# A change to a kernel

A Trainium2 kernel in raw Bass. Each change is traced through the code before it is run; then its result is given, and at the end why.

## The inputs

From the reference program:

~~~python
D_MODEL = 1024
BATCH = 1
SEQ = 512
DEPTH = 2
N_MIXERS = 2
N_LAYERS_A = (DEPTH + 1) // 2
N_LAYERS_B = DEPTH // 2
EPS = 1e-6
N_MOD = 6
MLA_HEADS = 16
Q_LORA = 512
KV_LORA = 256
QK_NOPE = 64
QK_ROPE = 32
V_HEAD = 64
ROPE_THETA = 10000.0
Q_BLOCK = 128
MASK_VALUE = -1e30
GDN_HEADS = 8
GDN_DK = 128
GDN_DV = 128
CONV_K = 4
CHUNK = 64
D_FF = 2816
N_EXPERTS = 8
TOP_K = 2
D_FF_EXPERT = 1408
MLA_IN = Q_LORA + KV_LORA + QK_ROPE
GDN_QKV = 2 * GDN_HEADS * GDN_DK + GDN_HEADS * GDN_DV
GDN_IN = GDN_QKV + GDN_HEADS * GDN_DV + 2 * GDN_HEADS
DEPTH_2 = 1
HEAD_DIM = 64
N_BRANCHES = 4
BRANCH_WIDTH = 256
RWKV_HEADS = 4
RWKV_WIDTH = RWKV_HEADS * HEAD_DIM
RWKV_DECAY_RANK = 64
RWKV_ICL_RANK = 64
RWKV_GATE_RANK = 128
RWKV_DECAY_SCALE = 0.606531
RWKV_LN_EPS = 64e-5
RWKV_COLS = 3 * RWKV_WIDTH + RWKV_DECAY_RANK + RWKV_ICL_RANK + RWKV_GATE_RANK
DIL_PATTERNS = ((128, 1), (512, 4), (2048, 16))
DIL_GROUPS = 3
DIL_HEADS_PER_GROUP = 4
DIL_QKV = DIL_HEADS * HEAD_DIM
def setup_inputs(seed=0):
    out = dict(first_inputs(seed))
    for name, value in second_inputs(seed + 1).items():
        if name != "x":
            out[name + "_2"] = value
    return out
def setup_inputs(seed=0):
    import zlib
    import numpy as np
    out = dict(_drawn_inputs(seed))
    spreads = {}
    factors = {'mla_q_norm': 6.69}
    for name, (base, spread) in spreads.items():
        noise = np.random.default_rng([zlib.crc32(name.encode()), seed]).standard_normal(out[name].shape)
        drawn = base * np.exp(spread * noise) if base else spread * noise
        out[name] = __import__('jax').numpy.asarray(drawn.astype(out[name].dtype))
    for name, factor in factors.items():
        out[name] = (out[name] * factor).astype(out[name].dtype)
    return out
~~~

## The kernel

This version passes the check below. Parts that the changes do not touch are left out, as marked.

~~~python
import math
from contextlib import ExitStack
import numpy as np
import concourse.bass as bass
from concourse import mybir
F32 = mybir.dt.float32
F32R = mybir.dt.float32r
I32 = mybir.dt.int32
ALU = mybir.AluOpType
ACT = mybir.ActivationFunctionType
AX = mybir.AxisListType.X
S = 512
P = 128
NEG = -1e30
FE = 1408
# ... lines 16 to 20 left out
def pieces(K, M):
    out, off = [], 0
    KB, MB = K // P, M // P
    for m0 in range(0, MB, 2):
        mw = min(2, MB - m0)
        step = -(-KB // -(-KB // 8))
        for k0 in range(0, KB, step):
            kc = min(step, KB - k0)
# ... lines 29 to 34 left out
    for _, k0, kc, m0, mw in pieces(K, M):
# ... lines 36 to 48 left out
def tables():
# ... lines 50 to 52 left out
    sl = slopes(12).reshape(3, 4)
    for g, (win, d) in enumerate(DIL):
        ok = (rel >= 0) & (rel % d == 0) & (rel <= win)
        for h in range(4):
            out.append(np.where(ok, -sl[g, h] * rel * 64.0 ** 0.5, NEG))
    for h in range(4):
        out.append(np.where(rel >= 0, -slopes(4)[h] * rel * 32.0 ** 0.5, NEG))
    return np.ascontiguousarray(np.stack(out).astype(np.float32))
# ... lines 61 to 68 stand in the diff
    c["blk64"] = same * 1.0
    for s in (1, 2, 4, 8, 16, 32, 64):
        c[f"lev{s}"] = -1.0 * ((i // (2 * s) == j // (2 * s)) & ((i // s) % 2 == 1) & ((j // s) % 2 == 0))
    c["mneg"] = np.where(j <= i, 0.0, NEG)
    c["up_s"] = ((j < i) & same) * 1.0
# ... lines 74 to 85 stand in the diff
    c["rank"] = np.broadcast_to(8.0 - np.arange(8), (P, 8))
    c["io8"] = np.broadcast_to(np.arange(8), (P, 8))
    c["lim"] = np.broadcast_to(128 * np.array(FEW), (P, 8))
# ... lines 89 to 95 stand in the diff
       ("lam", 128), ("sub", 64), ("dw", 62), ("dwb", 2), ("clg", 2), ("clb", 2)]
def params(a):
# ... lines 98 to 120 left out
    return np.concatenate([v[n].reshape(P, w) for n, w in PRM], axis=1)
def weights(a):
# ... lines 123 to 138 left out
    for e in range(2):
        sl = slice(e * FE, (e + 1) * FE)
# ... lines 141 to 158 left out
    for e in range(2):
        sl = slice(e * FE, (e + 1) * FE)
# ... lines 161 to 174 left out
for _g in range(8):
    WSHAPE[f"wk{_g}"] = (256, 128)
for _l, _n in ((0, 2), (1, 8), (2, 2)):
    for _e in range(_n):
# ... lines 179 to 184 stand in the diff
GT, EQ = ALU.is_gt, ALU.is_equal
def stream():
    out = []
    cond = [("ada0", n, True) for n in range(24)] + [("ada1", n, True) for n in range(24)]
    def w(name, ids):
        out.extend((name, n, False) for n in ids)
    def c(n):
# ... lines 192 to 198 stand in the diff
        if 1 < g < 7:
            c(1)
        w(f"wk{g}", [0])
# ... lines 202 to 239 left out
class Sem:
    def __init__(self, nc, name, known, core):
        self.h, self.name, self.core = nc.alloc_semaphore("s_" + name), name, core
        self.n, self.at, self.known, self.joined = 0, {}, known.get(name), 0
    def up(self, *events, by=1):
        self.n += by
        for e in events:
            self.at[(self.core.side, e) if self.core.side else e] = self.n
        return self.h, by
# ... lines 249 to 254 left out
        if not self.core.side and (1, event) in self.at:
# ... lines 256 to 262 left out
    def has(self, event):
        return self.find(event) is not None
    def now(self):
        return self, self.n
class Seq:
    def __init__(self, eng):
        self.do, self.seen = eng, {}
    def wait_ge(self, *marks):
        for sem, value in marks:
            if value > self.seen.get(sem.name, 0):
                self.do.wait_ge(sem.h, value)
                self.seen[sem.name] = value
def tt(e, out, x, y, op):
    return e.do.tensor_tensor(out, x, y, op)
# ... lines 277 to 280 left out
def act(e, out, x, f, **kw):
    return e.do.activation(out, x, f, **kw)
def free(use):
    return "free", use
class Space:
    pass
class Norm:
    def __init__(self, key, src, n, rs, gain, shift, dst, ring, src_ok, rs_ok, gain_ok=(), dst_ok=(), ring_ok=()):
        self.key, self.src, self.n, self.rs, self.gain, self.shift, self.dst, self.ring = key, src, n, rs, gain, shift, dst, ring
        self.src_ok, self.rs_ok, self.gain_ok, self.dst_ok, self.ring_ok = src_ok, rs_ok, gain_ok, dst_ok, ring_ok
class Core:
    def __init__(self, nc, d, items=None, stop=99):
        self.nc, self.d, self.stop = nc, d, stop
        self.known = items or {}
        self.p, self.a, self.v, self.g, self.s = Seq(nc.tensor), Seq(nc.scalar), Seq(nc.vector), Seq(nc.gpsimd), Seq(nc.sync)
        self.sems = []
# ... lines 297 to 302 stand in the diff
        self.parts = {n: pieces(*s) for n, s in WSHAPE.items()}
        self.halves = [k for k, (_, _, raw) in enumerate(self.list) if not raw]
        self.rank = {k: r for r, k in enumerate(self.halves)}
# ... lines 306 to 312 left out
    def sem(self, name):
        s = Sem(self.nc, name, self.known, self)
        self.sems.append(s)
        return s
    def at(self, name, shape, tile, dt=F32):
        return self.nc.alloc_sbuf_tensor_at(name, shape, dt, offset=BASE_SBUF + -(-int(tile * TILE) // 32) * 32)
    def memory(self):
        nc = self.nc
        self.ps = [nc.psum_tensor(f"ps{i}", [P, 512], F32).__enter__() for i in range(8)]
        n = sum(w for _, w in PRM)
        cst = constants()
        cw = sum(v.shape[1] for v in cst.values())
        small = self.at("small", [P, 4096], 0)
        self.prm_all, self.cst_all = small[:, 0:n], small[:, n:n + cw]
        o = n + cw
        self.mod = [small[:, o + 48 * i:o + 48 * i + 48] for i in range(2)]
# ... lines 329 to 334 stand in the diff
            o += w
        self.cst, o = {}, 0
# ... lines 337 to 343 stand in the diff
        self.sq = self.at("sq", [P, 512], 44)[:, :]
        part = self.at("part", [P, 2, 256], 45)
        self.part = [part[:, i, :] for i in range(2)]
    def c(self, n):
        return self.cst[n]
    def take(self, use, at=None):
        if at is None:
            at = self.rot[self.turn % len(self.rot)]
            self.turn += 1
        before, self.prev[at], self.use[self.side, use] = self.prev[at], use, at
        marks = [s(free(before)) for s in (self.A, self.V) if s.has(free(before))] if before else []
        assert marks or not before or self.A.known is None, (use, before)
        return self.ps[at], marks
    def bank(self, use):
        at = self.side, use
        return self.ps[self.use.get(at, self.known.get("use", {}).get(at, 0))]
    def banks(self, order):
        self.rot, self.turn = list(order), 0
    def size(self, i):
        name, n, _ = self.list[i]
        _, k0, kc, m0, mw = self.parts[name][n]
        return k0, kc, m0, mw
    def sync_load(self, upto):
# ... lines 367 to 386 stand in the diff
        return self.V(("raw", i)) if self.V.has(("raw", i)) else self.P(("w", i))
# ... lines 388 to 394 stand in the diff
        _, kc, _, mw = self.size(i)
        k = (0, (kc + 1) // 2, kc)
        return slice(k[half] * mw * P, k[half + 1] * mw * P), self.rank[i] % 2
# ... lines 398 to 412 stand in the diff
            if j is not None and (j, 1) not in self.made[e] and not self.list[j][2]:
                yield from ((j, half) for half in range(2) if (j, half) not in self.made[e])
    def act_ahead(self, name, n, more=True, halves=4):
        for j, half in list(self.due("a", name, n, more))[:halves]:
            self.made["a"].add((j, half))
            self.act_split(j, half)
    def dve_ahead(self, name, n, more=True, halves=4):
        for j, half in list(self.due("v", name, n, more))[:halves]:
            self.made["v"].add((j, half))
            self.dve_split(j, half)
    def halved(self, i):
        _, kc, _, mw = self.size(i)
        b = self.rank[i] % 2
        hi, lo = (t[:, b, 0:kc * mw * P].rearrange("p (k m) -> p k m", k=kc) for t in (self.wh, self.wl))
        return hi, lo, lambda kk: self.V(("lo", i, int(kk >= (kc + 1) // 2)))
    def pe_gemm(self, key, name, ids, X, ok, at=(None, None), lead=1):
        p = self.p
        Xh, Xl = X
        KB = WSHAPE[name][0] // P
        got, ids = {}, list(ids)
        for first in [ids[0:lead]] + [[n] for n in ids[lead:]]:
            todo = []
            for n in first:
                i = self.place[name, n]
                k0, kc, m0, mw = self.size(i)
# ... lines 438 to 442 left out
            for step, (n, i, m, kk) in enumerate(todo):
                k0, kc, m0, mw = self.size(i)
                hi, lo, wt = self.halved(i)
# ... lines 446 to 457 left out
    def pe_gemm_tok(self, key, name, ids, X, ok):
        p = self.p
        Xh, Xl = X
        for n in ids:
            i = self.place[name, n]
            _, kc, _, mw = self.size(i)
            hi, lo, wt = self.halved(i)
            for t in range(4):
                ps, vacant = self.take((key, n, t))
                ps, s = ps[:, 0:mw * P], slice(t * P, (t + 1) * P)
                p.wait_ge(*vacant)
                for kk in range(kc):
                    p.wait_ge(wt(kk), *ok(kk))
                    self.mm(ps, Xh[:, kk, s], hi[:, kk, :], kk == 0, False)
                    self.mm(ps, Xl[:, kk, s], hi[:, kk, :], False, False)
                    z = self.mm(ps, Xh[:, kk, s], lo[:, kk, :], False, kk == kc - 1)
                z.then_inc(*self.P.up((key, n, t), *([("w", i)] if t == 3 else [])))
    def mm(self, out, lhsT, rhs, start=True, stop=True):
        return self.p.do.matmul(out, lhsT, rhs, start=start, stop=stop, skip_group_check=True)
    def tr(self, out, in_, ident=None):
        return self.p.do.transpose(out, in_, self.c("ident") if ident is None else ident)
    def dve_ada(self, i, n):
# ... lines 480 to 486 stand in the diff
        for kk in range(1, 8):
            if kk % 2 == 0:
                yield
            v.wait_ge(V.now())
            stt(v, r, w[:, kk, :], self.cond[:, kk:kk + 1], r, MUL, ADD).then_inc(*V.up(*([("raw", k), ("part", i, n)] if kk == 7 else [])))
        yield
    def pe_ada(self, i, n):
# ... lines 494 to 500 left out
        for m in range(2):
            z = self.mm(self.modbank[:, 2 * o + m:2 * o + m + 1], r[:, m * P:(m + 1) * P], self.c("ones")[:, 0:1])
        z.then_inc(*self.P.up(("ada", i, n)))
    def pe_ada_raw(self, i, n):
# ... lines 505 to 514 stand in the diff
        z.then_inc(*self.P.up(("w", k), ("ada", i, n)))
    def dve_mod(self, i, c, n=None):
# ... lines 517 to 520 left out
        tt(v, self.mod[i][:, cols], self.bank(use)[:, 0:8], self.prm[f"ab{i}"][:, cols], ADD).then_inc(*self.V.up(use, free(use)))
    def dve_gain(self, key, i, which, norm):
# ... lines 523 to 525 left out
        v.wait_ge(self.V(("mod", i, which)), self.V(("mod", i, which + 1)))
        stt(v, dst, self.mod[i][:, 8 * which + 8:8 * which + 16], 1.0, self.prm[norm], ADD, MUL).then_inc(*self.V.up((key, "gain")))
# ... lines 528 to 535 left out
    def act_rstd(self, use, D, eps, dst, event, *marks, bias=None):
        a, A = self.a, self.A
        a.wait_ge(self.P(use), *marks)
        act(a, dst, self.bank(use)[:, :], ACT.Ln, bias=self.c(eps), scale=1.0 / D).then_inc(*A.up(free(use)))
        a.wait_ge(A.now())
        kw = {} if bias is None else {"bias": bias}
        act(a, dst, dst, ACT.Exp, scale=-0.5, **kw).then_inc(*A.up(event))
    def pe_total(self, use, src, mark, ones=None, more=None):
        ps, vacant = self.take(use)
        ones = self.c("ones") if ones is None else ones
        self.p.wait_ge(mark, *vacant)
        z = self.mm(ps[:, :], ones, src, True, more is None)
        if more:
            self.p.wait_ge(more[1])
            z = self.mm(ps[:, :], ones, more[0], False, True)
        z.then_inc(*self.P.up(use))
    def ring_of(self, N, m):
        return N.ring[m % len(N.ring)], ([self.V((N.key, "l", m - len(N.ring)))] if m >= len(N.ring) else list(N.ring_ok))
    def dve_norm(self, N, after=None):
        v, V = self.v, self.V
        def low(m):
            r, _ = self.ring_of(N, m)
            h, l = (t[:, m, :] for t in N.dst)
            v.wait_ge(self.A((N.key, "h", m)), *N.dst_ok)
            if N.shift is None:
                z = tt(v, l, r, h.bitcast(F32), SUB)
            else:
                z = stt(v, l, r, N.shift[:, m:m + 1], h.bitcast(F32), ADD, SUB)
            z.then_inc(*V.up((N.key, "l", m)))
            if after:
                after(m)
        for m in range(N.n):
            r, ok = self.ring_of(N, m)
            v.wait_ge(*N.src_ok(m), *N.rs_ok, *N.gain_ok, *ok)
            stt(v, r, N.src(m), N.gain[:, m:m + 1], N.rs, MUL, MUL).then_inc(*V.up((N.key, "n", m)))
            if m:
                low(m - 1)
        low(N.n - 1)
    def act_norm(self, N, after=None):
        a, A = self.a, self.A
        for m in range(N.n):
            r, _ = self.ring_of(N, m)
            h = N.dst[0][:, m, :]
            a.wait_ge(self.V((N.key, "n", m)), *N.dst_ok)
            if N.shift is None:
                act(a, h, r, ACT.Copy).then_inc(*A.up((N.key, "h", m)))
            else:
                act(a, h, r, ACT.Identity, bias=N.shift[:, m:m + 1]).then_inc(*A.up((N.key, "h", m)))
            if after:
                after(m)
# ... lines 586 to 592 left out
    def normed(self, key):
        return lambda q: [self.V((key, "l", q))]
    def act_high(self, key, dst, n, src, *marks):
        self.a.wait_ge(*marks)
        act(self.a, dst[0][:, n, :], src, ACT.Copy).then_inc(*self.A.up((key, "h", n)))
    def dve_low(self, key, dst, n, src, *marks, done=()):
        self.v.wait_ge(self.A((key, "h", n)), *marks)
        tt(self.v, dst[1][:, n, :], src, dst[0][:, n, :].bitcast(F32), SUB).then_inc(*self.V.up((key, "l", n), *done))
    def dve_add(self, key, m, src, g, mark, done=(), i=0, which=0):
        v, V = self.v, self.V
        v.wait_ge(mark, V(("mod", i, which)), V.now())
        stt(v, self.x[:, m, :], src, g[:, m:m + 1], self.x[:, m, :], MUL, ADD).then_inc(*V.up((key, "x", m), *done))
    def dve_sum(self, key, m, ring):
        v, V = self.v, self.V
# ... lines 607 to 609 left out
        tt(v, self.sq, self.sq, ring[m % len(ring)], ADD).then_inc(*V.up((key, "t", m)))
    def act_square(self, key, m, ring, scale, *marks):
# ... lines 612 to 614 left out
        if m > len(ring):
            a.wait_ge(self.V((key, "t", m - len(ring))))
        act(a, dst, self.x[:, m, :], ACT.Square, scale=scale).then_inc(*self.A.up((key, "q", m)))
class Mla:
    def mla(self):
        L = Space()
        L.X = tuple(self.at(n, [P, 8, 512], o, F32R) for n, o in (("xhi", 46), ("xlo", 54)))
        L.XK = tuple(t[:, 4:6, :] for t in L.X)
        L.V, L.O = self.at("mlav", [P, 4, 1024], 62), self.at("mlao", [P, 4, 1024], 70)
        L.raw = L.O[:, :, :].rearrange("p a b -> p (a b)").rearrange("p (m n) -> p m n", n=512)
        L.cs = self.at("rope", [P, 2, 512], 78)
        L.q = [self.at("mlaq", [96, 4, 512], 80)[:, i, :] for i in range(1)]
        q, k = self.at("mlaqh", [96, 4, 512], 80), self.at("mlakh", [96, 4, 512], 84)
        L.q, L.k = [q[:, i, :] for i in range(4)], [k[:, i, :] for i in range(4)]
# ... lines 629 to 646 stand in the diff
        self.mla_dve(L)
        self.fence = [s.now() for s in (self.P, self.A, self.V, self.G)]
        self.x_ok = [self.V(("wo", "x", 7))]
    def mla_units(self):
# ... lines 651 to 672 stand in the diff
        units = self.mla_units()
        more = None
# ... lines 675 to 687 left out
        def values(n):
            h, i = units[n]
            ps, vacant = self.take(("o", n))
            p.wait_ge(*vacant, A(free(("t", n))), A(("v", h // 4, 3)))
            for j in range(i + 1):
                z = self.mm(ps[:, 0:64], L.pt[n % 4][:, j * P:(j + 1) * P], L.V[:, j, h * 64:h * 64 + 64], j == 0, j == i)
            z.then_inc(*P_.up(("o", n)))
        for n in range(64 + 4):
            if n % 8 == 0 and n < 56:
                more = self.mla_project(L, n // 8 + 1)
            step = more if n % 8 and n < 64 else iter(())
# ... lines 699 to 716 left out
            z.then_inc(*P_.up(("ot", m)))
        for _ in self.pe_gemm("wo", "wo", range(4), L.X, lambda q: [V(("ot", "l", q))]):
# ... lines 719 to 765 stand in the diff
            if g >= 2:
                a.wait_ge(P_(("s", 8 * (g - 2) + 7)))
            for h in range(2):
                k = (2 * g + h) % 4
                act(a, L.q[k][0:64, :], self.bank(use)[64 * h:64 * h + 64, :], ACT.Copy).then_inc(*A.up(("qe", 2 * g + h), *([free(use)] if h else [])))
        def keys(g):
            use = (("k", g), 0)
            a.wait_ge(P_(use))
            for h in range(2):
                k = (2 * g + h) % 4
                act(a, L.k[k][0:64, :], self.bank(use)[64 * h:64 * h + 64, :], ACT.Copy).then_inc(*A.up(("ke", 2 * g + h), *([free(use)] if h else [])))
# ... lines 777 to 781 left out
        for n in range(64 + 4):
            g = n // 8 + 1
            if n < 64:
                w = (units[n][1] + 1) * P
                c, sl = L.cols[n % 6], L.sl[n % 5]
                a.wait_ge(V(("nm", n)))
                act(a, sl[:, 0:w], sl[:, 0:w], ACT.Exp, bias=c[:, 5:6], scale=L.scale, accum_out=c[:, 4:5]).then_inc(*A.up(("e", n)))
# ... lines 789 to 793 left out
            if 3 <= n < 67:
# ... lines 795 to 799 left out
                act(a, L.pt[u % 4][:, 0:w], self.bank(("t", u))[:, 0:w], ACT.Copy).then_inc(*A.up(free(("t", u))))
            if n % 8 == 3 and g < 8:
                queries(g)
            if n > 3:
# ... lines 804 to 806 left out
                if u < 4:
                    a.wait_ge(V(("nk", "l", 1)))
                act(a, L.O[:, i, h * 64:h * 64 + 64], self.bank(("o", u))[:, 0:64], ACT.Copy, scale=L.cols[u % 6][:, 6:7]).then_inc(*A.up(free(("o", u))))
# ... lines 810 to 819 left out
        self.last_square = L.tmp[1], A(("wo", "q", 7))
# ... lines 821 to 827 stand in the diff
        v.wait_ge(V.now())
# ... lines 829 to 833 left out
        ts(v, turns, turns, big, None, SUB).then_inc(*V.up())
        c1 = 6.28125
# ... lines 836 to 849 left out
        ts(v, L.cs[:, 0, :], ang, -lim, None, MAX).then_inc(*V.up("angles"))
# ... lines 851 to 879 stand in the diff
                    v.wait_ge(V.now())
                    tt(v, r[0:32, :], b[0:32, :], cos[0:32, :], MUL).then_inc(*V.up())
# ... lines 882 to 892 stand in the diff
        def queries(g):
# ... lines 894 to 915 left out
        for n in range(64 + 4):
            g = n // 8 + 1
            if n < 64:
                w = (units[n][1] + 1) * P
                c, sl = L.cols[n % 6], L.sl[n % 5]
# ... lines 921 to 942 left out
        for _ in more:
# ... lines 944 to 956 left out
        L = Space()
        L.X = tuple(self.at(n, [P, 8, 512], o, F32R) for n, o in (("fxhi", 46), ("fxlo", 54)))
        L.H = tuple(self.at(n, [P, 11, 512], o, F32R) for n, o in (("fhhi", 62), ("fhlo", 73)))
        L.acc = self.at("facc", [P, 8, 512], 84)
        t = self.at("ftmp", [P, 6, 512], 92)
        L.tmp = [t[:, i, :] for i in range(6)]
        L.rs = self.at("frs", [P, 512], 98)[:, :]
        return L
    def ffn_pe(self, L, layer, between=None):
        V = self.V
# ... lines 967 to 978 left out
    def ffn_act(self, L, layer, end, between=None):
        a, A, P_, V = self.a, self.A, self.P, self.V
# ... lines 981 to 1006 left out
    def ffn_dve(self, L, layer, end, between=None):
        v, V, P_, A = self.v, self.V, self.P, self.A
# ... lines 1009 to 1040 left out
        L = self.ffn_space()
        tmp, mark = L.tmp, list(self.fence)
        L.n = Norm("n2", lambda m: self.x[:, m, :], 8, L.rs, self.gain(0, 3), self.mod[0][:, 24:32], L.X, tmp,
                   lambda m: [self.V(("wo", "x", m))], [self.A("rs2")], [self.V(("n2", "gain"))], mark, mark)
# ... lines 1045 to 1098 left out
        L = self.ffn_space2()
        mark = list(self.fence)
        L.n = Norm("n6", lambda m: self.x[:, m, :], 8, L.rs, self.prm["fpre"], None, L.X, L.tmp,
                   lambda m: [self.V(("w2", "x", m))], [self.A("rs6")], (), mark, mark)
# ... lines 1103 to 1109 left out
        L = Space()
        L.X = tuple(self.at(n, [P, 8, 512], o, F32R) for n, o in (("lxhi", 46), ("lxlo", 54)))
        L.H = tuple(self.at(n, [P, 11, 512], o, F32R) for n, o in (("lhhi", 62), ("lhlo", 73)))
        L.acc = self.at("lacc", [P, 8, 512], 84)
        t = self.at("ltmp", [P, 6, 512], 92)
        L.tmp = [t[:, i, :] for i in range(6)]
        L.rs = self.at("lrs", [P, 512], 98)[:, :]
# ... lines 1117 to 1122 left out
        a, A, V = self.a, self.A, self.V
# ... lines 1124 to 1136 left out
        v, V, A = self.v, self.V, self.A
# ... lines 1138 to 1155 left out
class Gdn:
    LEVELS = (2, 4, 8, 16, 32, 64)
    def gdn(self):
        L = Space()
        L.X = tuple(self.at(n, [P, 8, 512], o, F32R) for n, o in (("gxhi", 46), ("gxlo", 54)))
        L.qkv, L.sz = self.at("qkv", [P, 24, 512], 62), self.at("gz", [P, 8, 512], 86)
        t = self.at("gtmp", [P, 6, 512], 94)
        L.tmp = [t[:, i, :] for i in range(6)]
        pad = self.at("gpad", [P, 3, 516], 100)
        L.pad = [pad[:, i, :] for i in range(3)]
        sm = self.at("gsmall", [P, 448], 100 + 3 * 516 / 512)
        L.small = sm[:, 0:384].rearrange("p (a n) -> p a n", a=12)
        L.ba = sm[:, 384:448].rearrange("p (c n) -> p c n", c=4)
        L.sm = lambda i: L.small[:, i, :]
        L.s3 = lambda i: L.small[:, i, :].rearrange("p (c h) -> p c h", c=4)
        L.of = lambda i, h: L.s3(i)[:, :, h:h + 1].broadcast_to([P, 4, P])
        L.rs = L.tmp[0]
        mark = list(self.fence)
        L.n = Norm("n3", lambda m: self.x[:, m, :], 8, L.rs, self.gain(1, 0), self.mod[1][:, 0:8], L.X, L.tmp[1:6],
                   lambda m: [self.V(("f0", "x", m))], [self.A("rs3")], [self.V(("n3", "gain"))], mark, mark)
# ... lines 1176 to 1185 left out
        L.lane = [slots[4 * i:4 * i + 4] for i in range(4)]
        L.ak, L.at = slots[16:24], slots[24:32]
        L.state = slots[32:36]
        self.banks(range(7))
        L.rounds = self.gdn_rounds()
# ... lines 1191 to 1195 left out
        L.X = tuple(self.at(n, [P, 8, 512], o, F32R) for n, o in (("gyhi", 46), ("gylo", 54)))
# ... lines 1197 to 1204 left out
        p, P_, A = self.p, self.P, self.A
        self.pe_total("xs3", self.sq, self.V(("f0", "t", 6)), more=self.last_square)
        for _ in self.pe_gemm("gin", "gin", range(16), L.X, self.normed("n3"), lead=2):
            pass
        for _ in self.pe_gemm("gba", "gba", [0], L.X, self.normed("n3")):
            pass
        ps, vacant = self.take("bat")
# ... lines 1212 to 1215 left out
        ps, vacant = self.take("gsum")
# ... lines 1217 to 1220 left out
        a, A, P_, V = self.a, self.A, self.P, self.V
# ... lines 1222 to 1247 left out
        act(a, L.sm(2), L.sm(2), ACT.Ln, bias=1.0).then_inc(*A.up("softplus"))
# ... lines 1249 to 1254 left out
        v, V, P_, A = self.v, self.V, self.P, self.A
# ... lines 1256 to 1318 left out
    def gdn_pe(self, L):
# ... lines 1320 to 1322 left out
        tri, ident, ones = self.c("tri"), self.c("ident"), self.c("ones")
        p.wait_ge(*self.fence)
        for r, live in enumerate(L.rounds):
            for h, st in live:
# ... lines 1327 to 1395 left out
                elif st >= 17:
                    c, half = (0, 1) if st == 17 else ((st - 16) // 2, (st - 16) % 2)
# ... lines 1398 to 2058 left out
class Branches:
# ... lines 2060 to 2115 left out
    def units_pe(self, U, between=None):
# ... lines 2117 to 2123 left out
        def turn(n):
            W = U.width(n)
# ... lines 2126 to 2133 left out
        def values(n):
            vs = [x for sg in U.units[n][0] for x in sg[3]]
            ps, vacant = self.take((U.key, "o", n))
            p.wait_ge(*vacant)
            for i, x in enumerate(vs):
                o, c = i * P // 512 * 512, i * P % 512
                p.wait_ge(U.evac(n, o)[1](free((U.key, "t", n, o))))
                z = self.mm(ps[:, 0:64], U.part(n, o)[:, c:c + P], x, i == 0, i == len(vs) - 1)
                if c == 384 or i == len(vs) - 1:
                    z.then_inc(*P_.up((U.key, "v", n, o), *([(U.key, "o", n)] if i == len(vs) - 1 else [])))
# ... lines 2144 to 2255 left out
        def load(h):
            for g, tb in enumerate(D.tab[h % 2]):
                a.do.dma_start(tb, self.d["tab"][1 + 4 * g + h][:, 512 - tb.shape[1]:512]).then_inc(*self.Dd[h % 2][g].up(("tab", h, g), by=16))
# ... lines 2259 to 2506 left out
    def merge_pe(self, L, M):
        p, P_ = self.p, self.P
        p.wait_ge(*self.fence)
        for m in range(8):
            for h in range(2):
# ... lines 2512 to 2514 left out
                hi, lo, wt = self.halved(k)
# ... lines 2516 to 2585 left out
class Rwkv:
# ... lines 2587 to 2665 left out
    def rwkv_in_act(self, R):
# ... lines 2667 to 2684 left out
        for m in range(2):
# ... lines 2686 to 2699 left out
            for n in range(4):
                use = ("tm", m, n)
                a.wait_ge(P_(use))
                act(a, R.tm[:, n, :, m * P:(m + 1) * P], self.bank(use)[:, :].rearrange("p (i f) -> p i f", i=4), ACT.Copy,
                    scale=-1.0 if n == 1 else 1.0).then_inc(*A.up(free(use)))
# ... lines 2705 to 2905 left out
    def rwkv_scan_act(self, L, R):
        a, A, P_, V = self.a, self.A, self.P, self.V
        two = lambda ap: ap.rearrange("p (m f) -> p m f", m=2)
        heads = lambda ap, n: ap.rearrange("p (m n f) -> p m n f", m=2, n=2)[:, :, n, :]
# ... lines 2910 to 2930 left out
    def rwkv_scan_dve(self, L, R):
        v, V, P_, A = self.v, self.V, self.P, self.A
        two = lambda ap: ap.rearrange("p (m f) -> p m f", m=2)
        heads = lambda ap, n: ap.rearrange("p (m n f) -> p m n f", m=2, n=2)[:, :, n, :]
# ... lines 2935 to 2937 left out
        for c in range(8):
# ... lines 2939 to 2962 left out
            if c % 2:
# ... lines 2964 to 2969 left out
                tt(v, O, O, wide(mean), SUB).then_inc(*V.up(("centred", i)))
# ... lines 2971 to 2973 left out
                tt(v, O, O, wide(var), MUL).then_inc(*V.up(("normed", i)))
# ... lines 2975 to 2979 left out
    def rwkv_scan_pool(self, R):
# ... lines 2981 to 2984 left out
        for i in range(4):
            O, b = R.U[:, i, :], four(R.sn[:, i, :])
            g.wait_ge(V(("normed", i)))
            tt(g, O, O, self.prm["lng"], MUL).then_inc(*G.up())
            g.wait_ge(G.now())
            tt(g, O, O, self.prm["lnb"], ADD).then_inc(*G.up())
            tt(g, b, four(R.tm[:, 3, i, :]), wide(R.bonus[:, 4 * i:4 * i + 4]), MUL).then_inc(*G.up())
            g.wait_ge(G.now())
# ... lines 2993 to 2998 stand in the diff
        self.Dz = [self.sem(f"blank{i}") for i in range(10)]
        self.sync_load(self.place["gu1_0", 0])
        for n, phase in enumerate([self.mla, self.ffn0, self.gdn, self.moe, self.branches, self.ffn2]):
# ... lines 3002 to 3006 left out
    def end(self):
        s = self.s
        for m in range(8):
            s.wait_ge((self.V if m in (2, 5, 7) else self.G)(("f2", "x", m)) if self.stop > 5 else self.x_ok[-1], *self.x_ok)
            s.do.dma_start(self.d["out"].rearrange("(p k n) -> p k n", p=P, k=8)[:, m, :], self.x[:, m, :]).then_inc(*self.De[m].up("out", by=16))
# ... lines 3012 to 3042 left out
~~~

## The check

Each version is built for the chip and then run in the instruction-level simulator with its race detector on. The run must end, and the outputs must be finite and agree with the reference within bounds. A version can fail by a data race, a semaphore race, a deadlock, NaN or inf, wrong values, a read of memory that it has not written, or a refusal by the build. The simulator fills memory that was never written with NaN and refuses most reads of bytes that still belong to an earlier tile.

## Change 1, to the kernel above

~~~diff
--- before.py
+++ after.py
@@ -61,8 +61,14 @@
 def constants():
     i, j = np.arange(P)[None, :], np.arange(P)[:, None]
     c = {}
+    half = 16
+    inv = (np.float32(10000.0) ** (-np.arange(half, dtype=np.float32) / np.float32(half)))
+    c["ones"] = np.ones((P, P))
+    c["inv"] = np.tile(inv, 8).reshape(P, 1)
+    c["sgn"] = np.where((np.arange(P) // 16) % 2 == 0, -1.0, 1.0).reshape(P, 1)
+    c["e6"] = np.full((P, 1), 1e-6)
+    c["e5"] = np.full((P, 1), 1e-5)
     c["ident"] = np.eye(P)
-    c["ones"] = np.ones((P, P))
     c["tri"] = (j <= i) * 1.0
     same = (i // 64) == (j // 64)
     c["tri64"] = ((j <= i) & same) * 1.0
@@ -74,12 +80,6 @@
     c["up_i"] = ((j <= i) & same) * 1.0
     c["up_n"] = ((j <= i) & same) * -1.0
     c["hsel"] = np.stack([np.arange(P) < 64, np.arange(P) >= 64], axis=1) * 1.0
-    half = 16
-    inv = (np.float32(10000.0) ** (-np.arange(half, dtype=np.float32) / np.float32(half)))
-    c["inv"] = np.tile(inv, 8).reshape(P, 1)
-    c["sgn"] = np.where((np.arange(P) // 16) % 2 == 0, -1.0, 1.0).reshape(P, 1)
-    c["e6"] = np.full((P, 1), 1e-6)
-    c["e5"] = np.full((P, 1), 1e-5)
     c["e64"] = np.full((P, 1), 64e-5)
     c["tiny"] = np.full((P, 1), 1e-24)
     c["lnq"] = np.full((P, 1), -0.5 * math.log(128.0))
@@ -89,7 +89,7 @@
     c["tok"] = np.arange(P)[:, None] + P * np.arange(4)
     c["base"] = np.broadcast_to(np.array(BASE), (P, 8))
     return {k: np.asarray(v, np.float32) for k, v in c.items()}
-PRM = [("ab0", 48), ("ab1", 48), ("c", 8), ("nm0", 8), ("nm1", 8), ("nf0", 8), ("nf1", 8), ("qn", 4), ("kvn", 2),
+PRM = [("c", 8), ("ab0", 48), ("nm0", 8), ("ab1", 48), ("nm1", 8), ("nf0", 8), ("nf1", 8), ("qn", 4), ("kvn", 2),
        ("cw", 96), ("alog", 8), ("dtb", 8), ("on", 1), ("fin", 8), ("wr", 64),
        ("mpre", 8), ("mpost", 8), ("fpre", 8), ("fpost", 8), ("gb", 32), ("mu", 8), ("w0", 2), ("a0", 2),
        ("kk", 2), ("ka", 2), ("rk", 2), ("wup", 256), ("gup", 256), ("lng", 256), ("lnb", 256),
@@ -179,6 +179,7 @@
         WSHAPE[f"gu{_l}_{_e}"] = (1024, 2 * FE)
         WSHAPE[f"dn{_l}_{_e}"] = (FE, 1024)
 NST = 3
+FIRST = 8
 TILE = 2048
 BASE_SBUF = 16512
 MUL, ADD, SUB, MAX, MIN = ALU.mult, ALU.add, ALU.subtract, ALU.max, ALU.min
@@ -192,7 +193,7 @@
         for _ in range(n):
             out.append(cond.pop(0))
     c(8)
-    w("win", range(4))
+    w("win", (2, 0, 1, 3))
     w("wv", range(4))
     for g in range(8):
         w("wq", [g])
@@ -297,6 +298,7 @@
         self.side = 0
         self.P, self.A, self.V, self.G = (self.sem(n) for n in ("matmuls", "scalar", "vector", "pool"))
         self.L = [self.sem(f"load{i}") for i in range(NST)]
+        self.E = [self.sem(f"first{i}") for i in range(FIRST - NST)]
         self.pinned = None
         self.list = stream()
         self.place = {(n, i): k for k, (n, i, _) in enumerate(self.list)}
@@ -329,6 +331,7 @@
         self.col = small[:, o + 96:o + 160]
         self.cond = small[:, o + 160:o + 168]
         self.spare = small[:, o + 168:4096]
+        self.heads = [(0, PRM[0][1]), (PRM[0][1], sum(w for _, w in PRM[0:3])), (n, n + sum(v.shape[1] for v in list(cst.values())[0:5]))]
         self.prm, o = {}, 0
         for name, w in PRM:
             self.prm[name] = self.prm_all[:, o:o + w]
@@ -337,7 +340,9 @@
         for name, v in cst.items():
             self.cst[name] = self.cst_all[:, o:o + v.shape[1]]
             o += v.shape[1]
-        self.st = self.at("stage", [P, NST, 2048], 8)
+        ring = self.at("stage", [P, NST, 2048], 8)
+        early = self.at("first", [P, FIRST - NST, 2048], 62)
+        self.st = [ring[:, i, :] for i in range(NST)] + [early[:, i, :] for i in range(FIRST - NST)]
         self.wh = self.at("whi", [P, 2, 2048], 20, F32R)
         self.wl = self.at("wlo", [P, 2, 2048], 28, F32R)
         self.x = self.at("x", [P, 8, 512], 36)
@@ -367,20 +372,27 @@
         s = self.s
         while self.sent < min(upto, len(self.list)):
             i = self.sent
-            if self.stop < 9 and self.P.known and i >= NST and not (self.V.has(("lo", i - NST, 1)) or self.V.has(("raw", i - NST)) or self.P.has(("w", i - NST))):
+            k = self.prior(i)
+            if self.stop < 9 and self.P.known and k is not None and not (self.V.has(("lo", k, 1)) or self.V.has(("raw", k)) or self.P.has(("w", k))):
                 return
             self.sent += 1
             name, n, _ = self.list[i]
             off, _, kc, _, mw = self.parts[name][n]
             w = kc * mw * P
-            if i >= NST:
-                s.wait_ge(self.used(i - NST))
+            if k is not None:
+                s.wait_ge(self.used(k))
             if name[:3] in ("gu1", "dn1"):
                 src = self.d[name[:3]].rearrange("(e f) -> e f", e=8)[bass.DynSlice(self.expert[int(name[4:])], 1), off:off + P * w]
                 src = src.rearrange("e (p n) -> (e p) n", p=P)
             else:
                 src = self.d[name][off:off + P * w].rearrange("(p n) -> p n", p=P)
-            s.do.dma_start(self.st[:, i % NST, 0:w], src).then_inc(*self.L[i % NST].up(i, by=16))
+            s.do.dma_start(self.stage(i)[:, 0:w], src).then_inc(*self.load(i).up(i, by=16))
+    def prior(self, i):
+        return None if i < FIRST else i - FIRST if i < FIRST + NST else i - NST
+    def stage(self, i):
+        return self.st[i if i < FIRST else (i - FIRST) % NST]
+    def load(self, i):
+        return self.E[i - NST] if NST <= i < FIRST else self.L[(i if i < NST else i - FIRST) % NST]
     def used(self, i):
         if not self.list[i][2]:
             return self.V(("lo", i, 1))
@@ -388,7 +400,7 @@
     def raw(self, name, n):
         i = self.place[name, n]
         _, kc, _, mw = self.size(i)
-        return i, self.st[:, i % NST, 0:kc * mw * P].rearrange("p (k m) -> p k m", k=kc)
+        return i, self.stage(i)[:, 0:kc * mw * P].rearrange("p (k m) -> p k m", k=kc)
     def after(self, i):
         return next((j for j in range(i + 1, min(i + NST, len(self.list))) if not self.list[j][2]), None)
     def cut(self, i, half):
@@ -398,15 +410,15 @@
     def act_split(self, j, half):
         a = self.a
         c, b = self.cut(j, half)
-        a.wait_ge(self.L[j % NST](j))
+        a.wait_ge(self.load(j)(j))
         if self.rank[j] >= 2:
             a.wait_ge(self.P(("w", self.halves[self.rank[j] - 2])))
-        act(a, self.wh[:, b, c], self.st[:, j % NST, c], ACT.Copy).then_inc(*self.A.up(("hi", j, half)))
+        act(a, self.wh[:, b, c], self.stage(j)[:, c], ACT.Copy).then_inc(*self.A.up(("hi", j, half)))
     def dve_split(self, j, half):
         v = self.v
         c, b = self.cut(j, half)
         v.wait_ge(self.A(("hi", j, half)))
-        tt(v, self.wl[:, b, c], self.st[:, j % NST, c], self.wh[:, b, c].bitcast(F32), SUB).then_inc(*self.V.up(("lo", j, half)))
+        tt(v, self.wl[:, b, c], self.stage(j)[:, c], self.wh[:, b, c].bitcast(F32), SUB).then_inc(*self.V.up(("lo", j, half)))
     def due(self, e, name, n, more):
         i = self.place[name, n]
         for j in (i, self.after(i) if more else None):
@@ -480,7 +492,7 @@
         v, V = self.v, self.V
         k, w = self.raw(f"ada{i}", n)
         r = self.part[n % 2]
-        v.wait_ge(self.L[k % NST](k), self.A("cond"))
+        v.wait_ge(self.load(k)(k), self.A("cond"))
         if i or n > 1:
             v.wait_ge(self.P(("ada", i, n - 2) if n > 1 else ("ada", 0, 22 + n)))
         ts(v, r, w[:, 0, :], self.cond[:, 0:1], None, MUL).then_inc(*V.up())
@@ -505,10 +517,10 @@
         p = self.p
         c, o = n // 4, n % 4
         if (0, ("mod", i, c)) not in self.use:
-            self.modbank, vacant = self.take(("mod", i, c), at=7)
+            self.modbank, vacant = self.take(("mod", i, c), at=7 - c)
             p.wait_ge(*vacant)
         k, w = self.raw(f"ada{i}", n)
-        p.wait_ge(self.L[k % NST](k), self.A("cond"))
+        p.wait_ge(self.load(k)(k), self.A("cond"))
         for m in range(2):
             for kk in range(8):
                 z = self.mm(self.modbank[:, 2 * o + m:2 * o + m + 1], w[:, kk, m * P:(m + 1) * P], self.cond[:, kk:kk + 1], kk == 0, kk == 7)
@@ -629,18 +641,18 @@
         L.kr, L.tab = self.at("krope", [96, 512], 88)[:, :], self.at("tab", [P, 512], 89)[:, :]
         t, b, pt = self.at("tmp", [P, 4, 512], 90), self.at("prob", [P, 5, 512], 94), self.at("probt", [P, 4, 512], 99)
         L.tmp, L.sl, L.pt = [t[:, i, :] for i in range(4)], [b[:, i, :] for i in range(5)], [pt[:, i, :] for i in range(4)]
-        L.rs = L.sl[0]
+        L.rs, L.rq = L.sl[0], L.pt[0]
+        L.XE = tuple(self.at(n, [P, 2, 512], o, F32R) for n, o in (("xkhi", 95), ("xklo", 97)))
         L.cols = [self.spare[:, 8 * i:8 * i + 8] for i in range(6)]
         L.scale = 96.0 ** -0.5
         L.raw_ok = lambda m: self.V(("win", "raw", m))
-        pe = [self.P(("win", 6))]
         L.n1 = Norm("n1", lambda m: self.x[:, m, :], 8, L.rs, self.gain(0, 0), self.mod[0][:, 0:8], L.X, L.tmp,
                     lambda m: [self.Dx("x")], [self.A("rs1")], [self.V(("n1", "gain"))],
                     (), [self.P(("sqx", 7)), self.V("rope")])
-        L.nq = Norm("nq", lambda m: L.raw[:, m, :], 4, L.rs, self.prm["qn"], None, L.X, L.tmp,
-                    lambda m: [L.raw_ok(m)], [self.A("rsq")], (), pe, [self.V("krope"), self.P("sumk")])
-        L.nk = Norm("nk", lambda m: L.raw[:, 4 + m, :], 2, L.rs, self.prm["kvn"], None, L.XK, L.tmp,
-                    lambda m: [L.raw_ok(4 + m)], [self.A("rsk")], (), pe, [self.V(("nq", "l", 3))])
+        L.nq = Norm("nq", lambda m: L.raw[:, m, :], 4, L.rq, self.prm["qn"], None, L.X, L.tmp,
+                    lambda m: [L.raw_ok(m)], [self.A("rsq")], (), [self.P(("win", 6))], [self.V("krope"), self.P("sumq")])
+        L.nk = Norm("nk", lambda m: L.raw[:, 4 + m, :], 2, L.rs, self.prm["kvn"], None, L.XE, [L.raw[:, 6, :], L.raw[:, 7, :]],
+                    lambda m: [L.raw_ok(4 + m)], [self.A("rsk")])
         self.banks(range(7))
         self.mla_pe(L)
         self.mla_act(L)
@@ -651,22 +663,24 @@
         return [(h, i) for h in range(16) for i in range(4)]
     def mla_project(self, L, g):
         yield from self.pe_gemm(("q", g), "wq", [g], L.X, self.normed("nq"), (5, 6))
-        yield from self.pe_gemm(("k", g), f"wk{g}", [0], L.XK, self.normed("nk"), (5, 6))
+        yield from self.pe_gemm(("k", g), f"wk{g}", [0], L.XK, self.normed("nk2"), (5, 6))
     def mla_pe(self, L):
         p, P_, A, V = self.p, self.P, self.A, self.V
-        p.wait_ge(self.Dc("cst"))
+        for n in range(4):
+            self.pe_ada_raw(0, n)
+        p.wait_ge(self.Dh[2]("constants head"))
         ps, vacant = self.take("sqx")
         for m in range(8):
             p.wait_ge(A(("sqx", m)), *vacant)
-            self.mm(ps[:, :], self.c("ones"), L.tmp[2 + m % 2], m == 0, m == 7).then_inc(*P_.up(("sqx", m)))
-        p.wait_ge(self.Dp("prm"))
-        for n in (2, 0, 1, 3, 4, 6, 5, 7):
-            (self.pe_ada_raw if n in (2, 4, 6) else self.pe_ada)(0, n)
-        for _ in self.pe_gemm("win", "win", range(4), L.X, self.normed("n1")):
-            pass
+            self.mm(ps[:, :], self.c("ones"), L.tmp[2 + m % 2], m == 0, m == 7).then_inc(*P_.up(("sqx", m), *(["sqx"] if m == 7 else [])))
+            if m % 2:
+                self.pe_ada_raw(0, 4 + m // 2)
+        for step, _ in enumerate(self.pe_gemm("win", "win", (2, 0, 1, 3), L.X, self.normed("n1"))):
+            if step == 23:
+                self.pe_total("sumk", L.tmp[1], V(("win", "sum", 5)))
         self.pe_total("sumq", L.tmp[0], V(("win", "sum", 3)))
-        self.pe_total("sumk", L.tmp[1], V(("win", "sum", 5)))
-        self.pe_gemm_tok("wv", "wv", range(4), L.XK, self.normed("nk"))
+        p.wait_ge(self.Dc("cst"))
+        self.pe_gemm_tok("wv", "wv", range(4), L.XE, self.normed("nk"))
         for _ in self.mla_project(L, 0):
             pass
         self.banks(range(5))
@@ -719,47 +733,50 @@
             pass
     def mla_act(self, L):
         a, A, P_, V = self.a, self.A, self.P, self.V
+        (c0, c1), (h0, h1), (k0, k1) = self.heads
+        n, w = self.prm_all.shape[1], self.cst_all.shape[1]
+        a.do.dma_start(self.prm_all[:, c0:c1], self.d["prm"][:, c0:c1]).then_inc(*self.Dh[0].up("c", by=16))
+        a.do.dma_start(self.cst_all[:, 0:k1 - n], self.d["cst"][:, 0:k1 - n]).then_inc(*self.Dh[2].up("constants head", by=16))
         a.do.dma_start(self.sq.bitcast(I32), self.d["pos"]).then_inc(*self.Do.up("pos", by=16))
-        a.do.dma_start(self.cst_all, self.d["cst"]).then_inc(*self.Dc.up("cst", by=16))
-        a.do.dma_start(self.prm_all, self.d["prm"]).then_inc(*self.Dp.up("prm", by=16))
         a.do.dma_start(self.x[:, :, :], self.d["x"].rearrange("(p k n) -> p k n", p=P, k=8)).then_inc(*self.Dx.up("x", by=16))
+        a.do.dma_start(self.prm_all[:, h0:h1], self.d["prm"][:, h0:h1]).then_inc(*self.Dh[1].up("params head", by=16))
+        a.wait_ge(self.Dh[0]("c"))
+        act(a, self.cond, self.prm["c"], ACT.Silu).then_inc(*A.up("cond"))
+        a.do.dma_start(self.prm_all[:, h1:n], self.d["prm"][:, h1:n]).then_inc(*self.Dp.up("prm", by=16))
+        a.do.dma_start(self.cst_all[:, k1 - n:w], self.d["cst"][:, k1 - n:w]).then_inc(*self.Dc.up("cst", by=16))
         a.do.dma_start(L.tab, self.d["tab"][0]).then_inc(*self.Dt[0].up("tab", by=16))
-        a.wait_ge(self.Dc("cst"), V("angles"))
+        a.wait_ge(self.Dh[2]("constants head"), V("angles"))
         act(a, L.cs[:, :, :], L.cs[:, :, :], ACT.Sin).then_inc(*A.up("sin"))
-        a.wait_ge(self.Dp("prm"))
-        act(a, self.cond, self.prm["c"], ACT.Silu).then_inc(*A.up("cond"))
         self.pin("natural_log_exp_and_others")
         a.wait_ge(self.Dx("x"))
         for m in range(8):
             if m >= 2:
                 a.wait_ge(P_(("sqx", m - 2)))
             act(a, L.tmp[2 + m % 2], self.x[:, m, :], ACT.Square).then_inc(*A.up(("sqx", m)))
-        a.wait_ge(P_(("sqx", 7)))
-        act(a, L.rs, self.bank("sqx")[:, :], ACT.Ln, bias=self.c("e6"), scale=1.0 / 1024).then_inc(*A.up(free("sqx")))
-        a.wait_ge(A.now())
-        act(a, L.rs, L.rs, ACT.Exp, scale=-0.5).then_inc(*A.up("rs1"))
-        self.act_ahead("win", 0)
-        self.act_norm(L.n1)
-        for n in range(4):
+        self.act_rstd("sqx", 1024, "e6", L.rs, "rs1")
+        self.act_ahead("win", 2, True, 2)
+        self.act_norm(L.n1, lambda m: self.act_ahead("win", 2) if m == 0 else None)
+        for pos, n in enumerate((2, 0, 1, 3)):
             self.act_ahead("win", n)
+            if pos == 1:
+                self.act_rstd("sumk", 256, "e6", L.rs, "rsk", V(("n1", "l", 7)))
+                self.act_norm(L.nk)
             for m in range(2 * n, min(2 * n + 2, 6)):
-                r = L.tmp[(0, 2, 3, 2, 1, 2)[m]]
-                a.wait_ge(V(("win", "raw", m)))
-                if m in (0, 4):
-                    a.wait_ge(V(("n1", "l", 7)))
-                elif m > 2:
-                    a.wait_ge(V(("win", "sum", {3: 1, 5: 3}.get(m, 2))))
+                r = (L.tmp[0], L.pt[1], L.pt[2], L.pt[3], L.tmp[1], L.tmp[2])[m]
+                a.wait_ge(V(("win", "raw", m)), V(("n1", "l", 7)))
                 act(a, r, L.raw[:, m, :], ACT.Square).then_inc(*A.up(("win", "sq", m)))
-        self.act_rstd("sumq", 512, "e6", L.rs, "rsq", V(("n1", "l", 7)))
-        self.act_norm(L.nq)
-        self.act_rstd("sumk", 256, "e6", L.rs, "rsk", V(("nq", "l", 3)))
-        self.act_norm(L.nk)
-        for n in range(4):
+        self.act_rstd("sumq", 512, "e6", L.rq, "rsq")
+        a.wait_ge(self.Dc("cst"), self.Dp("prm"))
+        def heads(n):
             self.act_ahead("wv", n)
             for t in range(4):
                 use = ("wv", n, t)
                 a.wait_ge(P_(use))
                 act(a, L.V[:, t, 256 * n:256 * n + 256], self.bank(use)[:, 0:256], ACT.Copy).then_inc(*A.up(free(use), ("v", n, t)))
+        self.act_ahead("wv", 0)
+        self.act_norm(L.nq, heads)
+        for m in range(2):
+            self.act_high("nk2", L.XK, m, L.raw[:, 6 + m, :], P_(("win", 6)))
         def queries(g):
             use = (("q", g), 2 * g)
             a.wait_ge(P_(use))
@@ -821,7 +838,7 @@
     def mla_dve(self, L):
         v, V, P_, A = self.v, self.V, self.P, self.A
         ang, turns = L.tmp[0], L.tmp[1]
-        v.wait_ge(self.Do("pos"), self.Dc("cst"))
+        v.wait_ge(self.Do("pos"), self.Dh[2]("constants head"))
         v.do.tensor_copy(ang, self.sq.bitcast(I32)).then_inc(*V.up("posread"))
         v.wait_ge(V.now())
         ts(v, ang, ang, self.c("inv"), None, MUL).then_inc(*V.up())
@@ -851,29 +868,26 @@
         v.wait_ge(A("sin"))
         ts(v, L.cs[:, 1, :], L.cs[:, 1, :], self.c("sgn"), None, MUL).then_inc(*V.up("rope"))
         cos, sin = L.cs[:, 0, :], L.cs[:, 1, :]
-        v.wait_ge(self.Dp("prm"))
-        for n in (0, 1, 3):
-            for _ in self.dve_ada(0, n):
-                pass
+        v.wait_ge(self.Dh[1]("params head"))
         self.dve_mod(0, 0)
-        for n in (5, 7):
-            for _ in self.dve_ada(0, n):
-                pass
         self.dve_mod(0, 1)
         self.dve_gain("n1", 0, 0, "nm0")
-        self.dve_ahead("win", 0)
         v.wait_ge(self.Dx("x"))
-        self.dve_norm(L.n1)
-        for n in range(4):
+        self.dve_ahead("win", 2, True, 2)
+        self.dve_norm(L.n1, lambda m: self.dve_ahead("win", 2) if m == 0 else None)
+        v.wait_ge(self.Dp("prm"), self.Dc("cst"))
+        for pos, n in enumerate((2, 0, 1, 3)):
             self.dve_ahead("win", n)
+            if pos == 1:
+                self.dve_norm(L.nk)
             for m in range(2 * n, min(2 * n + 2, 7)):
                 use = ("win", m)
                 v.wait_ge(P_(use))
                 if m < 6:
                     v.do.tensor_copy(L.raw[:, m, :], self.bank(use)[:, :]).then_inc(*V.up(free(use), ("win", "raw", m)))
                     if m not in (0, 4):
-                        r, s = L.tmp[(0, 2, 3, 2, 1, 2)[m]], L.tmp[0 if m < 4 else 1]
-                        v.wait_ge(A(("win", "sq", m)), V.now())
+                        r, s = (None, L.pt[1], L.pt[2], L.pt[3], None, L.tmp[2])[m], L.tmp[0 if m < 4 else 1]
+                        v.wait_ge(A(("win", "sq", 0 if m < 4 else 4)), A(("win", "sq", m)), V.now())
                         tt(v, s, s, r, ADD).then_inc(*V.up(("win", "sum", m)))
                 else:
                     b, r, r2 = self.bank(use), L.tmp[2], L.tmp[3]
@@ -882,11 +896,10 @@
                     tt(v, r2[0:32, :], b[32:64, :], sin[32:64, :], MUL).then_inc(*V.up(free(use)))
                     v.wait_ge(V.now())
                     tt(v, L.kr[64:96, :], r[0:32, :], r2[0:32, :], ADD).then_inc(*V.up("krope"))
-        self.dve_norm(L.nq)
-        v.wait_ge(A("rsk"))
-        self.dve_norm(L.nk)
-        for n in range(4):
-            self.dve_ahead("wv", n)
+        self.dve_ahead("wv", 0)
+        self.dve_norm(L.nq, lambda m: self.dve_ahead("wv", m))
+        for m in range(2):
+            self.dve_low("nk2", L.XK, m, L.raw[:, 6 + m, :])
         v.wait_ge(V("krope"))
         for k in range(4):
             v.do.tensor_copy(L.k[k][64:96, :], L.kr[64:96, :]).then_inc(*V.up("turned"))
@@ -2993,6 +3006,7 @@
             tt(g, four(O), four(O), b, ADD).then_inc(*G.up(("ro", i)))
 class Build(Core, Mla, Ffn, Gdn, Moe, Branches, Rwkv):
     def run(self):
+        self.Dh = [self.sem(f"head{i}") for i in range(3)]
         self.Do, self.Dc, self.Dp, self.Dx = (self.sem(n) for n in ("positions", "constants", "params", "x"))
         self.Dt = [self.sem(f"table{i}") for i in range(4)]
         self.De = [self.sem(f"out{i}") for i in range(8)]
~~~

### Trace

1. Hunks in order, contents only.
- `constants()`: `ones`, `inv`, `sgn`, `e6`, `e5` move to the front. `PRM` starts with `c`, `ab0`, `nm0`.
- `FIRST = 8`. The stream now orders `win` as 2, 0, 1, 3.
- Five semaphores `first0..4` are added, and `self.heads` holds three column ranges.
- `self.st` becomes three ring slots at tile 8 plus five slots of a new tensor `first` at tile 62.
- `sync_load`, `raw`, `act_split`, `dve_split`, `dve_ada`, `pe_ada_raw` go through `prior`, `stage`, `load`. In `pe_ada_raw` the mod bank is `7 - c`.
- MLA space: `rq` on `pt[0]`, `XE` at tiles 95 and 97, a new ring for `nk`, and changed waits for `nq` and `nk`.
- `mla_pe`: all eight ada pieces run raw on TensorE, `sumk` moves inside `win`, and `wv` reads `XE`.
- `mla_act`: split parameter and constant DMAs, early `cond`, interleaved norms, and the `nk2` copy.
- `mla_dve`: the `dve_ada` calls for pieces 0, 1, 3, 5 and 7 are gone, `nk` sits inside the `win` loop, and `nk2` lows are added.
- `run`: three semaphores `head0..2`.

2. Heads. `(c0, c1)` is (0, 8). `(h0, h1)` is (8, 8+48+8 = 64). `(k0, k1)` is (n, n + 128+1+1+1+1 = n+132). The DMAs cover `prm` 0:8, 8:64, 64:n and `cst` 0:132, 132:w, with no gap or overlap. `ab0` and `nm0` end at 64, so `dve_mod` and `dve_gain("n1")` after `Dh[1]` read loaded columns. `cond` reads `c` after `Dh[0]`. The trig code uses `inv` and `sgn`, and the norms use `e6`, all inside the 132 columns that `Dh[2]` covers.

3. Slot arithmetic. `c(8)` puts `ada0` pieces 0..7 at places 0..7. Loads 0..2 use `st[0..2]` and `load0..2`; loads 3..7 use `st[3..7]` and `first0..4`; load 8 (`win` 2) uses `st[0]` with `prior` 0; load 10 has `prior` 2; load 11 has `prior` 8 and slot (11-8)%3 = 0. Each load semaphore has one load in flight, because the next waits on `used(prior)`. That rotation is consistent.

4. Who can hold loads 0..7? `prior(i)` returns None for i < 8, so `sync_load` skips `s.wait_ge(self.used(k))`. All eight DMAs leave the sync queue at the kernel's start with no wait, and only their own consumers wait on them.

5. Where do the early slots lie? `TILE = 2048` bytes, and a [P, 512] F32 row is 2048 bytes, one tile. A slot of 2048 floats is 8192 bytes, four tiles. `self.at("first", [P, FIRST - NST, 2048], 62)` has 5 slots, 20 tiles:
- load 3: 62..66, load 4: 66..70 (`mlav`, 62..70)
- load 5: 70..74, load 6: 74..78 (`mlao` and `L.raw`, 70..78)
- load 7: 78..82.

The unchanged lines `L.cs = self.at("rope", [P, 2, 512], 78)` and `q = self.at("mlaq", ..., 80)` put the rope table at 78..80 and the first two query heads at 80..82. Slot 7 covers both.

6. Are the overlaps at 62..78 ordered? `L.raw` is written by VectorE after `P_(("win", m))`. Those matmuls need `n1`, whose gain comes from `dve_mod` on both mod banks, thus after the raw ada matmuls that read slots 3..6. TensorE matmuls complete in program order, as the Trainium skill's "TensorE: Matmul & The Clock Gate" states, and each ada piece waited for its own load. `L.V` is written later still, after `wv`. `L.q` at 80..82 is written from `wq` results, also later. These close.

7. Is `L.cs` at 78..80 ordered in the same way? It is written much earlier. `mla_dve` starts with `v.wait_ge(self.Do("pos"), self.Dh[2]("constants head"))` and runs the angle chain to `ts(v, L.cs[:, 0, :], ang, -lim, None, MAX).then_inc(*V.up("angles"))`. ScalarE then does `act(a, L.cs[:, :, :], L.cs[:, :, :], ACT.Sin)` after `Dh[2]` and `V("angles")`, and VectorE multiplies `L.cs[:, 1, :]` by `sgn` as `"rope"`. None of the changed waits in this chain names `first4` or a TensorE event for piece 7. The omitted lines inside the chain are unchanged, so they cannot name the new semaphore. A TensorE event there that follows piece 7 would be circular in part, since piece 7 is issued only after `sqx` 7, and the squares come after `Sin`, which waits on `"angles"`.

8. How large is load 7? `pe_ada_raw` reads `w[:, kk, m * P:(m + 1) * P]` for kk 0..7 and m 0..1, so the piece is 8 x 256 = 2048 floats, the full slot. Its first 1024 floats, kk 0..3, are exactly the two rows of `L.cs`, on all 128 partitions.

9. Following the two interleavings. If the DMA lands after the angles, it replaces cos and sin by ada weights. If it lands before, the angles and `Sin` replace kk 0..3 of piece 7, and `pe_ada_raw(0, 7)`, the last one, issued after `sqx` 7, multiplies trig values by `cond`. So no order gives right data for both: `L.cs` is kept until `krope` and later query rotation, while piece 7 is read after `"rope"` at the latest point of `sqx`. In either interleaving DMA and VectorE or ScalarE write the same bytes with nothing between them. The DMA runs on the sync queue, and no wait that covers its completion stands ahead of these writes.

10. The remaining places, briefly. Bank 7 holds mod 0 and bank 6 mod 1; bank 6 is in `banks(range(7))`, but `take` collects the `free` mark that `dve_mod` raises. `XE` at 95..99 shares `sl[1..4]`, whose softmax use follows `wv` on TensorE; `rq` at 99 is `pt[0]`, separate from squares in `pt[1..3]`. `nk` reuses `L.rs` after `V(("n1", "l", 7))`. `nk2` writes `L.XK` high after `P_(("win", 6))`, and its tiles 4..5 are apart from the four `nq` tiles. `nk`'s ring tiles `raw` 6 and 7 are left alone after `nk` until `nk2` has read them.

11. Could a deadlock come first? TensorE's ada 0..3 need only loads and `cond`; `cond` needs only `Dh[0]`. `sqx` m needs ScalarE squares after `Sin`, which needs VectorE angles, which needs `pos` and `Dh[2]`. VectorE's `dve_mod(0, 1)` needs ada 4..7 interleaved with `sqx`, whose squares need no VectorE work after `angles`. No cycle appears in the printed lines.

12. Weighing. The unordered pair of writes on tiles 78..80 exists on every schedule, near the kernel's start, before any output could show wrong values. The forecast is a data race between load 7's DMA into `first` slot 4 and the VectorE and ScalarE writes of `L.cs`; wrong values would only be its later consequence.

Verdict before the run: it fails with a data race (chance of passing: 4 in 100).

### Result

The version failed with a data race.

~~~text
RaceCondition: Single-core race (core 0)
WRITE(rope_299) without proper synchronization with prior op WRITE(first_51) that updates s_first4 to 16, but this WRITE only waited on s_first4 >= 0. The prior op is SDMA packets on HWDGE queue of SP (qSPDynamicHW) engines 0,1,2,3,4,5,6,7,8,9,10,11,12,13,14,15 (#7 on engine 0).
Prior Instruction I-64 :  SP DMACopy out=[dt.float32@first_51_set+8192:[[10240, 128], [1, 2048]]] in=[dt.float32@in_ada0_set+1835008:[[2048, 128], [1, 2048]]] queue=qSPDynamicHW mode=Copy oob_is_err=True cce_op=AluOpType.bypass single_packet=False ant_dge_precooked=True  update:S[s_first4]+=16
Current Instruction I-2611 : DVE TensorScalarPtr wait:S[s_vector]>=8 out=[dt.float32@rope_299_set+512:[[1024, 128], [1, 512]]] in=[dt.float32@tmp_305_set:[[2048, 128], [1, 512]], 3.1415925, -3.1415925] op0=AluOpType.min reverse0=False op1=AluOpType.max reverse1=False apply_transpose=False is_tensor_scalar_addr=False is_scalar_tensor_tensor=False is_tensor_tensor_scan=False negate_second_output=False  update:S[s_vector]++1
~~~

## Trying a fix

Steps 5, 7 and 9 found it: `first_51` at +8192 is slot 7's load, `s_first4` its completion count, and `rope_299` at +512 is `L.cs[:, 1, :]`. The repair tried here keeps the early slots off tiles 78..80; starting them at 58 leaves all five prefetches.

~~~diff
--- before.py
+++ after.py
@@ -342,5 +342,5 @@
             o += v.shape[1]
         ring = self.at("stage", [P, NST, 2048], 8)
-        early = self.at("first", [P, FIRST - NST, 2048], 62)
+        early = self.at("first", [P, FIRST - NST, 2048], 58)
         self.st = [ring[:, i, :] for i in range(NST)] + [early[:, i, :] for i in range(FIRST - NST)]
         self.wh = self.at("whi", [P, 2, 2048], 20, F32R)
~~~

The slots now cover tiles 58..78 and end where `L.cs` begins. The four added tiles are the upper half of `xlo`, first written by the `n1` lows after both mod banks and therefore after ada 0..7; `L.raw` and `L.V` are written later still. No space is added. The remaining risk is another fault hidden behind the first, or a left-out early use of `xlo`; neither looks likely from the printed lines. Chance of passing: 85 in 100.

The patched version passed the check.

The run confirms that slots on tiles 58 to 78 remove the race, and no second fault showed; the patched version was not run on a chip. The patch cures the fault. It adds no wait and gives up no prefetch or overlap. The slots now rely on `n1` writing `xlo` only after `dve_mod` has read both mod banks; the wait of `dve_mod` for the ada matmuls stands in left-out lines. By the printed lines a separate fifth slot at tile 80, over `mlaq`, would also serve; no run tested that.

## Why change 1 failed

The message reports a later write that is not ordered after the DMA's write to the same bytes. The later write is ordered if it waits for the semaphore that the DMA raises, either directly or through a chain of waits by way of other engines; here it does neither. Laying two tensors over the same bytes is allowed by the builder and orders nothing.

Before the change, staging used only the ring at tiles 8 to 20, so no load could reach the rope table.

A chip would be harmed (not run). If the DMA lands last, it destroys cos and sin. If it lands first, the angles overwrite kk 0 to 3 of piece 7.

The trace in hindsight. One clause of step 9 goes too far: it has piece 7 read after `"rope"`, but `pe_ada_raw(0, 7)` waits for its load and `cond` and is issued behind `sqx` 7, whose squares follow `Sin`, and no printed wait puts it behind the `sgn` multiply that raises `"rope"`. The forecast does not rest on that clause. Steps 5 and 7 decided it, and they hold.

The message names a write to row 1 of the rope table, which stands in left-out lines. Step 7 quoted the row 0 clamp and the `Sin`, and argued that the hidden lines could not name the new semaphore. The result settles that doubt. Steps 6, 10 and 11 found no second fault, and the patched version agrees as far as the simulator's check goes.

To carry over. When a DMA staging buffer is laid over tensors of a later phase and its first loads carry no wait, list every tensor in its byte range with that tensor's earliest write, set-up tables included. Check that each such write is ordered, directly or through a chain of waits, after the last read of the staged data.
